# A change to a kernel

A Trainium2 kernel in Tile. Each change is traced through the code before it is run; then its result is given, and at the end why.

## The inputs

From the reference program:

~~~python
D_MODEL = 1024
BATCH = 1
SEQ = 256
DEPTH = 2
D_MIX = D_MODEL
D_RG = D_MIX // 2
RG_BLOCKS = 8
RG_BLOCK_W = D_RG // RG_BLOCKS
CONV_W = 4
RG_C = 8.0
GLA_HEADS = 4
GLA_VD = D_MIX - D_RG
GLA_KD = GLA_VD // 2
GLA_DK = GLA_KD // GLA_HEADS
GLA_DV = GLA_VD // GLA_HEADS
GLA_RANK = 16
GLA_TAU = 16.0
GLA_CHUNK = 64
D_IN = 2 * D_RG + 2 * GLA_KD + 2 * GLA_VD + GLA_RANK
D_FF = 2816
N_EXPERTS = 8
TOP_K = 2
N_DENSE = (DEPTH + 1) // 2
N_MOE = DEPTH // 2
EPS = 1e-6
CHUNK = 64
Q_BLOCK = 128
MLA_HEADS = 8
Q_LORA = 384
KV_LORA = 256
QK_NOPE = 64
QK_ROPE = 32
V_HEAD = 64
ROPE_THETA = 10000.0
MLSTM_HEADS = 8
MLSTM_HEAD_DIM = 64
MLSTM_W = MLSTM_HEADS * MLSTM_HEAD_DIM
MLSTM_CONV = 4
FFN_CONV = 3
MLA_W = MLA_HEADS * V_HEAD
IN_SIZES = (Q_LORA, KV_LORA, QK_ROPE,
            MLSTM_W, MLSTM_W, MLSTM_W, MLSTM_W,
            MLSTM_HEADS, MLSTM_HEADS,
            D_MODEL, D_MODEL)
IN_COLS = sum(IN_SIZES)
_drawn_inputs = setup_inputs
def setup_inputs(seed=0):
    out = dict(first_inputs(seed))
    for name, value in second_inputs(seed + 1).items():
        if name != "x":
            out[name + "_2"] = value
    return out
def setup_inputs(seed=0):
    import zlib
    import numpy as np
    out = dict(_drawn_inputs(seed))
    spreads = {}
    factors = {'rg_conv_b': 4.186,
     'rg_ba': 8.0,
     'rg_bx': 8.0,
     'gla_bg': 3.702,
     'gla_norm_g': 3.716,
     'norm_mix_w_2': 8.0,
     'q_norm_w_2': 8.0,
     'kv_norm_w_2': 8.0,
     'mlstm_conv_b_2': 64.0,
     'mlstm_head_norm_w_2': 8.0,
     'norm_ffn_w_2': 5.994,
     'ffn_conv_b_2': 6.382,
     'final_norm_w_2': 8.128}
    for name, (base, spread) in spreads.items():
        noise = np.random.default_rng([zlib.crc32(name.encode()), seed]).standard_normal(out[name].shape)
        drawn = base * np.exp(spread * noise) if base else spread * noise
        out[name] = __import__('jax').numpy.asarray(drawn.astype(out[name].dtype))
    for name, factor in factors.items():
        out[name] = (out[name] * factor).astype(out[name].dtype)
    return out
~~~

## The kernel

This version passes the check below. Parts that the changes do not touch are left out, as marked.

~~~python
# ... lines 1 to 4 stand in the diff
F32 = mybir.dt.float32
F32R = mybir.dt.float32r
I32 = mybir.dt.int32
U32 = mybir.dt.uint32
AF = mybir.ActivationFunctionType
ALU = mybir.AluOpType
AX = mybir.AxisListType
PSUM = bass.MemoryType.PSUM
P = 128
D = 1024
S = 256
KC = 8
EPS = 1e-6
DFF = 2816
NEXP = 8
# ... lines 20 to 26 stand in the diff
def constants():
    blocks, off = [], 0
    def put(name, a):
        nonlocal off
        full = np.zeros((P, a.shape[1]), np.float32)
        full[: a.shape[0]] = a
        CONST_COLS[name] = (off, a.shape[1])
        off += a.shape[1]
        blocks.append(full)
# ... lines 36 to 39 left out
    same = (i[:, None] // 64) == (i[None, :] // 64)
# ... lines 41 to 43 left out
    put("slots", np.tile(i[None, :] + 1, (P, 1)))
    put("experts", np.tile(np.arange(8)[None, :], (P, 1)))
# ... lines 46 to 58 left out
    first = (i % 32) < 16
    put("sgn_q", np.where(first, 1.0, -1.0)[:, None])
    put("sgn_k", np.where((i < 96) == first, -1.0, 1.0)[:, None])
    return np.concatenate(blocks, 1).astype(np.float32)
constants()
NCONST = sum(n for _, n in CONST_COLS.values())
class Kern:
    KP = 2
    def __init__(self, tc, A, out, ctx, dbg=None):
# ... lines 68 to 72 left out
        self.xp = pool("acts", bufs=1)
        self.ps = pool("psum", bufs=4, space=PSUM)
        self.uid = 0
        self.extra, self.turn, self.ahead = None, 0, []
    def nm(self, s):
        self.uid += 1
        return f"{s}_{self.uid}"
    def t(self, pool, shape, tag, dt=F32, bufs=None):
        kw = {} if bufs is None else {"bufs": bufs}
# ... lines 82 to 87 stand in the diff
    def tick(self):
        self.credit += self.rate
        while self.credit >= 1:
            self.credit -= 1
            if next(self.ada_it, "end") == "end":
                self.rate = self.credit = 0
    def stage(self, shape):
        n = NWS + (NEXTRA if self.extra else 0)
        self.turn = (self.turn + 1) % n
# ... lines 97 to 99 left out
    def halves(self, shape):
        return [self.t(self.wp, shape, n, F32R, NWH) for n in ("wh", "wl")]
    def wload(self, src, kc, n):
        if self.ahead:
            return self.ahead.pop(0)
        self.tick()
        f = self.stage((P, kc, n))
        h, l = self.halves((P, kc, n))
        self.nc.sync.dma_start(out=f, in_=src.rearrange("(k p) n -> p k n", p=P))
        self.nc.scalar.copy(h, f)
        self.nc.vector.tensor_tensor(l, f, h, ALU.subtract)
        return h, l
    def pieces(self, src, nk, c0, n):
        k = 0
        while k < nk:
            kc = min(self.KP * 512 // n, nk - k)
            h, l = self.wload(src[k * P:(k + kc) * P, c0:c0 + n], kc, n)
            for j in range(kc):
                yield k + j, h[:, j], l[:, j]
            k += kc
    def mm3(self, out, a, b, start, stop):
        mm = self.nc.tensor.matmul
        mm(out, lhsT=a[0], rhs=b[0], start=start, stop=False)
        mm(out, lhsT=a[0], rhs=b[1], start=False, stop=False)
        mm(out, lhsT=a[1], rhs=b[0], start=False, stop=stop)
    def wstat(self, src, c0, n, hT, nk=KC, tag="mm"):
        nt = n // P
        banks = [self.bank(tag, (P, 2, S)) for _ in range((nt + 1) // 2)]
        for k, wh, wl in self.pieces(src, nk, c0, n):
            for c in range(nt):
                cs = slice(c * P, (c + 1) * P)
                last = k == nk - 1 and (c % 2 == 1 or c == nt - 1)
                self.mm3(banks[c // 2][:, c % 2], (wh[:, cs], wl[:, cs]),
                         (hT[0][:, k, :], hT[1][:, k, :]), k == 0 and c % 2 == 0, last)
        return banks
    def xstat(self, src, c0, n, hT, nk=KC, tag="mm"):
        banks = [self.bank(tag) for _ in range(2)]
        for k, wh, wl in self.pieces(src, nk, c0, n):
            for t in range(2):
                ts = slice(t * P, (t + 1) * P)
                self.mm3(banks[t][:, :n], (hT[0][:, k, ts], hT[1][:, k, ts]), (wh, wl), k == 0, k == nk - 1)
        return banks
    def split(self, h, l, src):
        self.nc.scalar.copy(h, src)
        self.nc.vector.tensor_tensor(l, src, h, ALU.subtract)
    def split_scaled(self, h, l, src, w):
        self.nc.scalar.activation(h, src, AF.Copy, scale=w)
        self.nc.vector.scalar_tensor_tensor(l, src, w, h, op0=ALU.mult, op1=ALU.subtract)
    def transpose(self, out, in_):
        n = in_.shape[0]
        self.nc.tensor.transpose(out, in_, self.ident[:n, :n])
    def setup(self):
# ... lines 152 to 164 left out
        self.rp = self.ctx.enter_context(self.tc.tile_pool(name="rows", bufs=2))
        def columns(specs, tag, eng, pre=None):
            total = sum(n for _, _, n in specs)
            rows = self.t(self.rp, (P, P), "rows")
            r = 0
            for _, ap, n in specs:
                eng.dma_start(out=rows[r:r + n, :], in_=ap)
                r += n
            if pre is not None:
                pre()
            ps = self.bank("mm")
            self.transpose(ps[:, :total], rows[:total, :])
            cols = self.t(self.cp, (P, total), tag)
            nc.vector.tensor_copy(cols, ps[:, :total])
            r = 0
            for name, _, n in specs:
                self.col[name] = cols[:, r:r + n]
                r += n
# ... lines 183 to 189 left out
        self.XT = self.t(self.xp, (P, KC, S), "XT")
        def load_x():
# ... lines 192 to 196 left out
            columns([(("ada_b", 0), v(A["ada_b"][0]), 48), (("ada_b", 1), v(A["ada_b"][1]), 48),
                     (("norm_mix_g", 0), v(A["norm_mix_g"][0]), 8), (("norm_mix_g", 1), v(A["norm_mix_g"][1]), 8)],
                    "cols_b", nc.sync)
            for b in range(4):
                ps = self.bank("mm", (P, 2, S))
# ... lines 202 to 205 left out
                nc.scalar.copy(self.XT[:, 2 * b:2 * b + 2], ps)
        self.load_x = load_x
        def soon():
            specs = []
            for i in range(2):
# ... lines 211 to 213 left out
                specs.append((("rg_conv_w", i), v2(A["rg_conv_w"][i]), 16))
            columns(specs, "cols_1", nc.scalar)
# ... lines 216 to 220 left out
        self.rw = self.t(self.cp, (P, KC, NEXP), "rw")
        def later():
            nc.gpsimd.dma_start(out=self.rw, in_=A["router_w"][0].rearrange("(k p) e -> p k e", p=P))
            specs = []
            for i in range(2):
# ... lines 226 to 228 left out
                specs.append((("mlstm_conv_w_2", i), v2(A["mlstm_conv_w_2"][i]), 32))
            columns(specs, "cols_2", nc.gpsimd)
            columns([(("ada_b", 2), v(A["ada_b_2"][0]), 48), (("ada_b", 3), v(A["ada_b_2"][1]), 48),
                     ("final_g", v(A["final_g"]), 8), ("final_norm_w_2", v(A["final_norm_w_2"]), 8)], "cols_3", nc.gpsimd)
            for i in range(2):
                columns([(("ffn_conv_w_2", i, 0), v(A["ffn_conv_w_2"][i, 0]), 44),
                         (("ffn_conv_w_2", i, 1), v(A["ffn_conv_w_2"][i, 1]), 44)], f"cols_f{i}a", nc.gpsimd)
                columns([(("ffn_conv_w_2", i, 2), v(A["ffn_conv_w_2"][i, 2]), 44),
                         (("ffn_conv_b_2", i), v(A["ffn_conv_b_2"][i]), 44)], f"cols_f{i}b", nc.gpsimd)
        self.later = later
    def operand(self, shape=(P, 4, S)):
        return [self.t(self.xp, shape, "y4", F32R, 4) for _ in range(2)]
    def scr(self, shape, dt=F32):
        return self.t(self.xp, shape, "nrm", dt, 6)
    def softplus8(self, pool, lam):
        nc = self.nc
        n = lam.shape[1]
        tmp = [self.t(pool, (P, n), f"sp{j}") for j in range(6)]
        z, w, w2, acc, m, r = tmp
        nc.scalar.activation(z, lam, AF.Abs)
        nc.scalar.activation(z, z, AF.Exp, scale=-1.0)
# ... lines 250 to 252 left out
        nc.vector.tensor_tensor(w2, w, w, ALU.mult)
        nc.vector.memset(acc, 1.0 / 17)
        for d in (15, 13, 11, 9, 7, 5, 3, 1):
            nc.vector.tensor_tensor(acc, acc, w2, ALU.mult)
# ... lines 257 to 259 left out
        nc.vector.tensor_scalar(acc, acc, 2.0, None, op0=ALU.mult)
        nc.vector.tensor_tensor(acc, acc, m, ALU.add)
        res = self.t(self.cp, (P, n), self.nm("sp8"))
        nc.vector.tensor_scalar(res, acc, 8.0, None, op0=ALU.mult)
        return res
    def ada_unit(self, i, grp):
# ... lines 266 to 268 left out
        acc = self.t(self.xp, (P, D), "ada", bufs=2)
        for k in range(KC):
            f = self.stage((P, D))
            nc.sync.dma_start(out=f, in_=w[k * P:(k + 1) * P, grp * D:(grp + 1) * D])
            cc = c[:, k:k + 1]
            if k == 0:
                nc.vector.tensor_scalar(acc, f, cc, None, op0=ALU.mult)
            else:
                nc.vector.scalar_tensor_tensor(acc, f, cc, acc, op0=ALU.mult, op1=ALU.add)
            if k == 3:
                self.ada_finish()
            yield
        self.ada_open = (i, grp, acc)
    def ada_finish(self):
        if self.ada_open is None:
            return
        nc = self.nc
        i, grp, acc = self.ada_open
        self.ada_open = None
        li = i % 2
        ps = self.bank("mm")
        for k in range(KC):
            nc.tensor.matmul(ps[:, k:k + 1], lhsT=acc[:, k * P:(k + 1) * P], rhs=self.one_col,
                             start=(k == 0), stop=(k == KC - 1))
        m = self.modcol(i, grp)
        nc.vector.tensor_tensor(m, ps[:, :KC], self.col["ada_b", i][:, grp * 8:grp * 8 + 8], ALU.add)
        if grp in (1, 4):
            g = self.col[(("norm_mix_g", "norm_ffn_g") if i < 2 else ("norm_mix_w_2", "norm_ffn_w_2"))[grp // 4], li]
            nc.vector.scalar_tensor_tensor(m, m, 1.0, g, op0=ALU.add, op1=ALU.mult)
    def ada_all(self, start=0):
        self.mod = [self.t(self.cp, (P, 48), f"modt{i}") for i in range(4)]
        for i in range(start, 4):
# ... lines 301 to 306 stand in the diff
    def need(self, i, *grps):
        while not {(i, g) for g in grps} <= self.ada_done:
            next(self.ada_it, None)
        if self.ada_open is not None and self.ada_open[:2] in {(i, g) for g in grps}:
            self.ada_finish()
    def rstd(self, ss, n, count, tag="rstd"):
        nc = self.nc
        v = self.t(self.xp, (P, n), tag + "v", bufs=4)
        nc.vector.tensor_scalar(v, ss, 1.0 / count, EPS, op0=ALU.mult, op1=ALU.add)
        r = self.t(self.xp, (P, n), tag, bufs=4)
        nc.gpsimd.tensor_tensor(r, v, self.nhalf[:, :n], ALU.pow)
        return r
    def token_rms(self):
        nc = self.nc
        ps = self.bank("mm")
        for k in range(KC):
            sq = self.t(self.xp, (P, S), "sq", bufs=3)
            nc.scalar.activation(sq, self.XT[:, k], AF.Square)
            for t in range(2):
                nc.tensor.matmul(ps[:, t:t + 1], lhsT=sq[:, t * P:(t + 1) * P], rhs=self.one_col,
                                 start=(k == 0 and t == 0), stop=(k == KC - 1 and t == 1))
        return self.rstd(ps[:, 0:2], 2, D, tag="rstd2")
# ... lines 329 to 332 left out
    def bcast(self, r):
        nc = self.nc
        ps = self.bank("mm")
# ... lines 336 to 339 left out
    def double_norm(self, g, gsc):
        nc = self.nc
        w = self.t(self.cp, (P, KC, 2), "onesg")
        nc.vector.memset(w[:, :, 0], 1.0)
        nc.vector.tensor_tensor(w[:, :, 1], g, g, ALU.mult)
        gg = self.t(self.cp, (P, KC), "gscg")
        nc.vector.tensor_tensor(gg, g, gsc, ALU.mult)
        ps = self.bank("mm", (P, 2, 2))
        for k in range(KC):
            sq = self.t(self.xp, (P, S), "sq", bufs=3)
            nc.scalar.activation(sq, self.XT[:, k], AF.Square)
            for t in range(2):
                nc.tensor.matmul(ps[:, :, t], lhsT=sq[:, t * P:(t + 1) * P], rhs=w[:, k],
                                 start=(k == 0 and t == 0), stop=(k == KC - 1 and t == 1))
        v1, v2 = self.t(self.xp, (P, 2), "ss1", bufs=1), self.t(self.xp, (P, 2), "ss2", bufs=1)
        nc.vector.tensor_scalar(v1, ps[:, 0], 1.0 / D, EPS, op0=ALU.mult, op1=ALU.add)
        nc.vector.scalar_tensor_tensor(v2, v1, EPS * D, ps[:, 1], op0=ALU.mult, op1=ALU.add)
        r1, r2 = [self.t(self.xp, (P, 2), "rstd2", bufs=4) for _ in range(2)]
        nc.vector.tensor_scalar(v2, v2, 1.0 / D, None, op0=ALU.mult)
# ... lines 359 to 361 left out
        def apply():
            for k in range(KC):
                nc.vector.scalar_tensor_tensor(self.XT[:, k], self.XT[:, k], g[:, k:k + 1], rb1, op0=ALU.mult, op1=ALU.mult)
        return gg, rb2, apply
    def norm_mod(self, sh, gsc, rb=None):
        nc = self.nc
        rb = self.token_rstd() if rb is None else rb
        h = self.t(self.xp, (P, KC, S), "hTh", F32R)
        l = self.t(self.xp, (P, KC, S), "hTl", F32R)
        for q in range(2):
            f = self.scr((P, 4, S))
            for j in range(4):
                k = q * 4 + j
                nc.vector.scalar_tensor_tensor(f[:, j], self.XT[:, k], gsc[:, k:k + 1], rb, op0=ALU.mult, op1=ALU.mult)
                nc.scalar.activation(h[:, k], f[:, j], AF.Identity, bias=sh[:, k:k + 1])
                nc.vector.scalar_tensor_tensor(l[:, k], f[:, j], sh[:, k:k + 1], h[:, k], op0=ALU.add, op1=ALU.subtract)
        return h, l
    def residual(self, acc, gate):
        for k in range(KC):
            self.nc.vector.scalar_tensor_tensor(self.XT[:, k], acc[k // 2][:, k % 2], gate[:, k:k + 1], self.XT[:, k],
                                                op0=ALU.mult, op1=ALU.add)
    def final_norm(self, g, dst=None):
        nc = self.nc
        rb = self.token_rstd()
        for k in range(KC):
# ... lines 387 to 401 left out
    def down(self, acc, src, r0, nk, aT, first, last):
        for k in range(0, nk, self.KP):
            kc = min(self.KP, nk - k)
            for n in range(2):
                wh, wl = self.wload(src[r0 + k * P:r0 + (k + kc) * P, n * 512:(n + 1) * 512], kc, 512)
                for c in range(4):
                    cs = slice(c * P, (c + 1) * P)
# ... lines 409 to 412 left out
    def hybrid(self, i, hT, mp):
        nc, A, col = self.nc, self.A, self.col
        w_in = A["w_in"][i]
        T = lambda shape, tag, dt=F32, bufs=None: self.t(mp, shape, tag, dt, bufs)
# ... lines 417 to 432 left out
        ps = self.bank("acc")
# ... lines 434 to 437 left out
        ps = self.bank("acc", (P, 2, S))
# ... lines 439 to 445 left out
        nc.scalar.activation(ax, ax, AF.Exp, scale=-1.0)
        nc.scalar.activation(ax, ax, AF.Ln, bias=self.one_col)
# ... lines 448 to 455 left out
        nc.scalar.activation(e1, d1, AF.Exp, scale=1.0 / 16)
        nc.scalar.activation(e2, d1, AF.Exp, scale=-1.0 / 16)
        nc.scalar.activation(e3, B, AF.Exp, scale=1.0 / 16)
        nc.scalar.activation(d2, d2, AF.Exp, scale=1.0 / 16)
# ... lines 460 to 485 left out
        ps = self.bank("acc", (P, 4, P))
# ... lines 487 to 491 left out
        st = {}
# ... lines 493 to 561 left out
        nc.scalar.activation(a_, r_, AF.Exp, scale=-1.0)
# ... lines 563 to 578 left out
    def swiglu(self, hT, fp):
        nc, A = self.nc, self.A
        w1, w3, w2 = A["ffn_w1"][0], A["ffn_w3"][0], A["ffn_w2"][0]
        groups = [(g * 512, min(512, DFF - g * 512)) for g in range((DFF + 511) // 512)]
        acc = None
        pend = None
        for c0, n in groups + [(None, 0)]:
            cur = None
            if c0 is not None:
                h1 = self.wstat(w1, c0, n, hT)
# ... lines 589 to 593 left out
                h3 = self.wstat(w3, c0, n, hT)
                aH, aL = self.operand((P, n // P, S))
# ... lines 596 to 598 left out
                cur = (c0, n, aH, aL)
            if acc is None:
                acc = self.acc_banks()
            if pend is not None:
                p0, pn, pH, pL = pend
                self.down(acc, w2, p0, pn // P, (pH, pL), p0 == 0, p0 + pn == DFF)
            pend = cur
        return acc
    def router_prep(self, sh, gsc):
        nc, rw = self.nc, self.rw
        rwg, rc = self.t(self.cp, (P, KC, NEXP), "rwg"), self.t(self.cp, (P, NEXP), "rc")
        nc.vector.tensor_tensor(rwg, rw, gsc[:, :, None].to_broadcast([P, KC, NEXP]), ALU.mult)
        ps = self.bank("mm")
        for k in range(KC):
            nc.tensor.matmul(ps[:, :NEXP], lhsT=sh[:, k:k + 1].to_broadcast([P, P]), rhs=rw[:, k],
                             start=(k == 0), stop=(k == KC - 1))
        nc.vector.tensor_copy(rc, ps[:, :NEXP])
        return rwg, rc
    def moe(self, sh, gsc, router, pools, mid):
        nc, A = self.nc, self.A
        w1, w3, w2 = A["moe_w1"][0], A["moe_w3"][0], A["moe_w2"][0]
        gate = self.modcol(1, 5)
        mo, ep, experts = pools
        T = lambda shape, tag, dt=F32, bufs=None: self.t(mo, shape, tag, dt, bufs)
        ss = T((P, 2, 2), "ss")
        rows = {}
        for q in range(2):
            for t in range(2):
                ps = rows[t, q] = self.bank("mm")
                for j in range(4):
                    self.transpose(ps[:, j * P:(j + 1) * P], self.XT[:, q * 4 + j, t * P:(t + 1) * P])
                sq = self.t(self.xp, (P, 512), "tmp", bufs=1)
                nc.scalar.activation(sq, ps, AF.Square, accum_out=ss[:, t, q:q + 1])
        rwg, rc = router
        ps = self.bank("acc", (P, 2, NEXP))
        for k in range(KC):
            for t in range(2):
                nc.tensor.matmul(ps[:, t], lhsT=self.XT[:, k, t * P:(t + 1) * P], rhs=rwg[:, k],
                                 start=(t == 0 and k == 0), stop=(t == 1 and k == KC - 1))
        total = T((P, 2), "total")
        nc.vector.tensor_tensor(total, ss[:, :, 0], ss[:, :, 1], ALU.add)
        r = self.rstd(total, 2, D, tag="rstd2")
        lg = T((P, 2, NEXP), "lg")
# ... lines 642 to 649 left out
        sel, gates, oh = T((P, 2, NEXP), "sel"), T((P, 2, NEXP), "gates"), T((P, 2, NEXP), "oh")
        ids = self.c["experts"][:, None, :].to_broadcast([P, 2, NEXP])
        nc.vector.tensor_tensor(sel, ids, mf[:, :, 0:1].to_broadcast([P, 2, NEXP]), ALU.is_equal)
        nc.vector.tensor_tensor(oh, ids, mf[:, :, 1:2].to_broadcast([P, 2, NEXP]), ALU.is_equal)
        both = T((P, 2, NEXP), "both")
        nc.vector.tensor_tensor(both, sel, oh, ALU.add)
        ps = self.bank("acc", (P, 2, NEXP))
# ... lines 657 to 659 left out
        pos = T((P, 2, NEXP), "pos")
        placed = nc.vector.scalar_tensor_tensor(pos, ps, 1.0, both, op0=ALU.add, op1=ALU.mult).ins
        htH, htL = (self.t(self.xp, (P, 2, D), n, F32R) for n in ("hTh", "hTl"))
        for (t, q), ps in rows.items():
            cs = slice(q * 512, (q + 1) * 512)
            self.split(htH[:, t, cs], htL[:, t, cs], ps)
        with self.tc.issue_after(placed):
# ... lines 667 to 671 left out
            nc.vector.tensor_tensor(ex, ex, rs, ALU.mult)
            for t in range(2):
                nc.vector.tensor_scalar(gates[:, t], sel[:, t], rs[:, t:t + 1], None, op0=ALU.mult)
                nc.vector.scalar_tensor_tensor(gates[:, t], oh[:, t], ex[:, t:t + 1], gates[:, t], op0=ALU.mult, op1=ALU.add)
        ps = self.bank("acc")
        for t in range(2):
            nc.tensor.matmul(ps[:, :NEXP], lhsT=self.ones, rhs=both[:, t], start=(t == 0), stop=(t == 1))
        cnt, cnti = T((P, 1), "cnt"), T((P, 1), "cnti", I32)
# ... lines 680 to 813 stand in the diff
                    nc.sync.dma_start(out=w[:, :, :n], in_=src.rearrange("(k p) n -> p k n", p=P))
                    return w
                for c0, n in groups:
                    out = []
                    for w in (w1, w3):
                        ps = self.bank("mm")
                        for k in range(0, KC, 2):
                            wt = load(w[e][k * P:(k + 2) * P, c0:c0 + n], n)
                            for j in range(2):
                                nc.tensor.matmul(ps[:, :n], lhsT=x[:, k + j], rhs=wt[:, j, :n],
                                                 start=(k + j == 0), stop=(k + j == KC - 1))
                        out.append(ps)
                    s = self.t(fp, (P, 512), "fs")
                    nc.scalar.activation(s[:, :n], out[0][:, :n], AF.Silu)
                    nc.vector.tensor_tensor(s[:, :n], out[1][:, :n], s[:, :n], ALU.mult)
                    ps = self.bank("mm", (P, 4, P))
                    nk = n // P
                    for j in range(nk):
                        self.transpose(ps[:, j], s[:, j * P:(j + 1) * P])
                    a = self.t(fp, (P, 4, P), "fa")
                    nc.vector.tensor_copy(a[:, :nk], ps[:, :nk])
                    for k in range(0, nk, 2):
                        for h in range(2):
                            wt = load(w2[e][c0 + k * P:c0 + (k + 2) * P, h * 512:(h + 1) * 512], 512)
# ... lines 838 to 853 stand in the diff
        nc.vector.tensor_scalar(ang, pf, C["inv"], None, op0=ALU.mult)
        magic = 12582912.0
        res = []
        for phase in (0.0, 0.25):
            n, r = (b1[:, 2], b2[:, 0]) if phase else (b2[:, 1], b2[:, 2])
            nc.vector.tensor_scalar(n, ang, 1.0 / TWO_PI, phase, op0=ALU.mult, op1=ALU.add)
            nc.vector.tensor_scalar(n, n, magic, None, op0=ALU.add)
            nc.vector.tensor_scalar(n, n, -magic, None, op0=ALU.add)
# ... lines 862 to 872 left out
            res.append(r)
        sn, cs = res
        nc.vector.tensor_copy(self.rot["c"], cs)
        nc.vector.tensor_scalar(self.rot["s"], sn, C["sgn_k"], None, op0=ALU.mult)
        nc.vector.tensor_copy(self.rot["q"][64:96], cs[64:96])
        nc.vector.tensor_scalar(self.rot["q"][96:128], sn[96:128], C["sgn_q"][96:128], None, op0=ALU.mult)
    def chan_norm(self, F, n, count, w, H, L):
        nc = self.nc
        sq = self.scr((P, n, S))
        nc.scalar.activation(sq, F, AF.Square)
        ps = self.bank("acc")
# ... lines 884 to 890 left out
        self.split(H, L, F)
    def mixer2(self, i, hT, mp):
        nc, A, col = self.nc, self.A, self.col
        w_in = A["w_in_2"][i]
        T = lambda shape, tag, dt=F32, bufs=None: self.t(mp, shape, tag, dt, bufs)
        E8 = lambda dt=F32: T((P, 8, S), "e8", dt, 4)
        E4 = lambda shape, dt=F32: self.t(self.xp, shape, "nrm", dt, 6)
        gb = T((40, 1), "gb")
        gw = self.stage((P, KC, 40))
# ... lines 900 to 904 left out
        gh, gl = self.halves((P, KC, 40))
        self.split(gh, gl, gw)
        pgate = self.bank("acc")
        for k in range(KC):
            self.mm3(pgate[:40, :S], (gh[:, k], gl[:, k]), (hT[0][:, k], hT[1][:, k]), k == 0, k == KC - 1)
        b1 = self.wstat(w_in, 0, 512, hT)
        Fq, Fk = E4((P, 3, S)), E4((P, 2, S))
        (qH, qL), (vH, vL) = self.operand((P, 3, S)), self.operand((P, 2, S))
        nc.scalar.copy(Fq[:, 0:2], b1[0])
        nc.vector.tensor_copy(Fq[:, 2], b1[1][:, 0])
        nc.vector.tensor_copy(Fk[:, 0], b1[1][:, 1])
        b2 = self.wstat(w_in, 512, 256, hT)
        kr = E4((32, S))
        nc.scalar.copy(Fk[:, 1], b2[0][:, 0])
        nc.vector.tensor_copy(kr, b2[0][:32, 1])
# ... lines 920 to 924 left out
        def conv(g):
            bs = self.wstat(w_in, 672 + g * 512, 512, hT)
            for b in range(2):
                for j in range(2):
                    c = g * 4 + b * 2 + j
                    nc.scalar.activation(mqk[:, c], bs[b][:, j], AF.Identity, bias=cb[:, c:c + 1], scale=cw[:, 24 + c:25 + c])
                for j in range(2):
                    c = g * 4 + b * 2 + j
                    x, u = bs[b][:, j], mqk[:, c]
# ... lines 934 to 940 left out
        G, R = E4((8, 4, S)), E4((8, 4, S))
        ig, lf, Bc, Mx = G[:, 0], G[:, 1], G[:, 2], G[:, 3]
        tmp, mn = R[:, 0], R[:, 1]
# ... lines 944 to 946 left out
        nc.scalar.activation(tmp, tmp, AF.Exp, scale=-1.0)
        nc.scalar.activation(tmp, tmp, AF.Ln, bias=self.one_col[:8])
# ... lines 949 to 955 left out
        for n in range(4):
            cs = slice(n * 64, (n + 1) * 64)
# ... lines 958 to 960 left out
        wi, fl, ws, nM = R[:, 0], R[:, 1], R[:, 2], R[:, 3]
# ... lines 962 to 967 left out
        ps = self.bank("acc", (P, 2, 4, 8))
# ... lines 969 to 974 left out
        ps = self.bank("acc", (P, 4, 4))
# ... lines 976 to 1001 left out
        for g in range(2):
            wh, wl = self.wload(A["w_ukv_2"][i][:, g * 512:(g + 1) * 512], 2, 512)
            for b in range(2):
                ps = self.bank("acc", (P, 2, S))
                for hh in range(2):
                    cs = slice((b * 2 + hh) * P, (b * 2 + hh + 1) * P)
# ... lines 1008 to 1020 left out
        ps = self.bank("acc", (P, 2, S))
# ... lines 1022 to 1096 left out
        st = [T((P, 4, 65), f"st{n}") for n in range(3)]
# ... lines 1098 to 1111 left out
        for t in range(2):
# ... lines 1113 to 1132 left out
            for q in range(2):
                pi = self.bank("acc", (P, 4, 65))
                r = slice(q * 64, q * 64 + 64)
                for n in (2 * t, 2 * t + 1):
                    half = slice((n % 2) * 64, (n % 2) * 64 + 64)
# ... lines 1138 to 1165 left out
            for c in range(4):
                self.split_scaled(ylH[:, c, ts], ylL[:, c, ts], ps[:, c], hw[:, c:c + 1])
        gm = E8()
        for g in range(2):
            bs = self.wstat(w_in, 2736 + g * 512, 512, hT)
            for b in range(2):
                nc.scalar.activation(gm[:, g * 4 + b * 2:g * 4 + b * 2 + 2], bs[b], AF.Sigmoid)
        for g in range(2):
            bs = self.wstat(A["w_br_mla_2"][i], g * 512, 512, (ymH, ymL), nk=4)
            for b in range(2):
                c = slice(g * 4 + b * 2, g * 4 + b * 2 + 2)
                nc.vector.tensor_tensor(gm[:, c], bs[b], gm[:, c], ALU.mult)
        mgs = []
        for g in range(2):
# ... lines 1180 to 1183 left out
            mgs.append(mg)
        mH, mL = E8(F32R), E8(F32R)
        for g in range(2):
            mg = mgs[g]
            bs = self.wstat(A["w_br_mlstm_2"][i], g * 512, 512, (ylH, ylL), nk=4)
            for b in range(2):
                c = slice(g * 4 + b * 2, g * 4 + b * 2 + 2)
                nc.vector.tensor_tensor(mg[:, b * 2:b * 2 + 2], bs[b], mg[:, b * 2:b * 2 + 2], ALU.mult)
                nc.vector.tensor_tensor(gm[:, c], gm[:, c], mg[:, b * 2:b * 2 + 2], ALU.add)
                self.split(mH[:, c], mL[:, c], gm[:, c])
        acc = self.acc_banks()
        self.down(acc, A["w_out_2"][i], 0, 8, (mH, mL), True, True)
        return acc
    def conv_ffn(self, i, hT, fp):
        nc, A, col = self.nc, self.A, self.col
        wu, wd = A["ffn_w_up_2"][i], A["ffn_w_down_2"][i]
        groups = [(g * 512, min(512, DFF - g * 512)) for g in range((DFF + 511) // 512)]
        taps = [col["ffn_conv_w_2", i, j] for j in range(3)]
        cb = col["ffn_conv_b_2", i]
        acc, pend = None, None
        def conv(c0, n, tile):
            banks = self.wstat(wu, c0, n, hT)
            for b in range((n // P + 1) // 2):
                cs = range(2 * b, min(2 * b + 2, n // P))
                for c in cs:
                    k = c0 // P + c
                    nc.scalar.activation(tile[:, c], banks[b][:, c % 2], AF.Identity, bias=cb[:, k:k + 1],
                                         scale=taps[2][:, k:k + 1])
                for c in cs:
                    k = c0 // P + c
# ... lines 1214 to 1218 left out
        for c0, n in groups + [(None, 0)]:
            cur = None
            if c0 is not None:
                ua = self.t(fp, (P, n // P, S), "ua", bufs=2)
                uv = self.t(fp, (P, n // P, S), "uv", bufs=2)
                conv(c0, n, ua)
                nc.scalar.activation(ua, ua, AF.Gelu_apprx_tanh)
                conv(DFF + c0, n, uv)
                aH, aL = self.operand((P, n // P, S))
                nc.vector.tensor_tensor(ua, ua, uv, ALU.mult)
                self.split(aH, aL, ua)
                cur = (c0, n, aH, aL)
            if acc is None:
                acc = self.acc_banks()
            if pend is not None:
                p0, pn, pH, pL = pend
                self.down(acc, wd, p0, pn // P, (pH, pL), p0 == 0, p0 + pn == DFF)
            pend = cur
        return acc
    def run(self, stop=None, block2_only=False):
# ... lines 1239 to 1245 stand in the diff
        rb = self.token_rstd()
        if block2_only:
            self.soon()
            self.later()
        moe, experts = ExitStack(), ExitStack()
        for i in range(0 if not block2_only else 2, 2):
            self.need(i, 0, 1)
            hT = self.norm_mod(self.modcol(i, 0), self.modcol(i, 1), rb=rb if i == 0 else None)
# ... lines 1254 to 1256 left out
            with self.tc.tile_pool(name=f"mix{i}", bufs=1) as mp:
                rg, gl = self.hybrid(i, hT, mp)
            if i == 1:
                mo = moe.enter_context(self.tc.tile_pool(name="moe", bufs=1))
                ep = experts.enter_context(self.tc.tile_pool(name="experts", bufs=2))
# ... lines 1262 to 1265 left out
            if i == 1:
                self.extra, self.turn, self.rate = ep, TURN, 0
                ahead = [self.wload(A[w][0][0][k * P:(k + 2) * P, :512], 2, 512) for w, k in PRE]
# ... lines 1269 to 1275 left out
                self.later()
            self.need(i, 3, 4)
            if i == 0:
                self.rate = RATES[1]
                hT = self.norm_mod(self.modcol(i, 3), self.modcol(i, 4))
                with self.tc.tile_pool(name=f"ffn{i}", bufs=1) as fp:
                    acc = self.swiglu(hT, fp)
                    self.need(i, 5)
# ... lines 1284 to 1290 stand in the diff
            if stop == f"xf{i}":
                return
        if stop == "x1":
            self.final_norm(self.col["final_g"])
            return
        for i in range(2, 4):
            self.need(i, 0, 1)
            if i == 2 and not block2_only:
# ... lines 1299 to 1306 left out
            with self.tc.tile_pool(name=f"mix{i}", bufs=1) as mp:
# ... lines 1308 to 1315 left out
            with self.tc.tile_pool(name=f"ffn{i}", bufs=1) as fp:
                acc = self.conv_ffn(i - 2, hT, fp)
# ... lines 1318 to 1322 left out
def build(tc, A, out, dbg=None, stop=None):
    with ExitStack() as ctx:
# ... lines 1325 to 1327 left out
def kernel(**inputs):
    import concourse.bacc as bacc
    import concourse.tile as tile
    from concourse.bass_utils import run_bass_kernel_spmd
# ... lines 1332 to 1337 left out
    out = nc.dram_tensor("out_0_dram", (1, S, D), F32, kind="ExternalOutput").ap()
# ... lines 1339 to 1342 left out
~~~

## The check

Each version is built for the chip and then run in the instruction-level simulator with its race detector on. The run must end, and the outputs must be finite and agree with the reference within bounds. A version can fail by a data race, a semaphore race, a deadlock, NaN or inf, wrong values, a read of memory that it has not written, or a refusal by the build. The simulator fills memory that was never written with NaN and refuses most reads of bytes that still belong to an earlier tile. Tile gives a tile its slot at its first write; tiles of one tag take their slots in the order in which the code first writes them, while other ready work may be reordered; a deadlock over slots is found when the kernel is built.

## Change 1, to the kernel above

~~~diff
--- before.py
+++ after.py
@@ -1,4 +1,4 @@
-from contextlib import ExitStack, nullcontext
+from contextlib import ExitStack, contextmanager
 import numpy as np
 import concourse.bass as bass
 from concourse import mybir
@@ -20,7 +20,9 @@
 TWO_PI = 6.283185307179586
 CONST_COLS = {}
 TURN = 13
-COLL = 2560
+MID = (6, 1)
+LA = 5
+ORD = [mybir.EngineType.Activation, mybir.EngineType.DVE, mybir.EngineType.PE]
 PRE = [('moe_w1',0),('moe_w1',2),('moe_w1',4),('moe_w1',6),('moe_w3',0),('moe_w3',2)]
 NWS, NEXTRA, NWH = 5, 9, 6
 RATES = [0.85, 0.9, 0.6, 0.5, 0.35, 0.4, 0.2]
@@ -82,6 +84,18 @@
         return pool.tile(list(shape), dt, tag=tag, name=self.nm(tag), **kw)
     def bank(self, tag="mm", shape=(P, 512)):
         return self.ps.tile(list(shape), F32, tag=tag, name=self.nm(tag))
+    @contextmanager
+    def ordered(self, before, engines):
+        traced = self.nc.cur_bb.bb.instructions
+        last = traced[-1]
+        yield
+        start = next(k for k in reversed(range(len(traced))) if traced[k] is last) + 1
+        for ins in traced[start:]:
+            if ins.engine in engines:
+                if ins.engine in before:
+                    self.tc.add_manual_dep(ins, before[ins.engine], mybir.DependencyInfo(
+                        mybir.DependencyClass.NoSync, mybir.DependencyReason.DATA))
+                before[ins.engine] = ins.name
     def save(self, name, tile_ap):
         if name in self.dbg:
             self.nc.sync.dma_start(out=self.dbg[name], in_=tile_ap)
@@ -301,6 +315,8 @@
             for grp in (1, 0, 2, 4, 3, 5):
                 yield from self.ada_unit(i, grp)
                 self.ada_done.add((i, grp))
+                if self.ada_pause:
+                    yield
         self.ada_finish()
     def modcol(self, i, grp):
         return self.mod[i][:, grp * 8:grp * 8 + 8]
@@ -680,134 +696,192 @@
         nc.vector.tensor_reduce(cnt, ps[:, :NEXP], AX.X, ALU.max)
         nc.vector.tensor_copy(cnti, cnt)
         def select(pool, e, base):
-            mr = self.t(pool, (P, 2, P), "pmr", F32R, bufs=2)
+            mr, m = self.t(pool, (P, 2, P), "pmr", F32R, bufs=2), self.t(pool, (P, 2, P), "pm", bufs=2)
             for t in range(2):
                 nc.vector.tensor_scalar(mr[:, t], self.c["slots"], float(base), pos[:, t, e:e + 1],
                                         op0=ALU.add, op1=ALU.is_equal)
-            m = self.t(pool, (P, 2, P), "pm", bufs=2)
             nc.vector.tensor_copy(m, mr)
+            return mr, m
+        def dispatch(pool, e, m, dt):
             ps = self.bank("mm")
             for t in range(2):
                 nc.tensor.matmul(ps[:, 0:1], lhsT=m[:, t], rhs=r[:, t:t + 1], start=(t == 0), stop=False)
                 nc.tensor.matmul(ps[:, 1:2], lhsT=m[:, t], rhs=gates[:, t, e:e + 1], start=False, stop=(t == 1))
             sg = self.t(pool, (P, 2), "sgate", bufs=2)
             nc.vector.tensor_copy(sg, ps[:, 0:2])
-            return mr, m, sg
-        def gather(mr, sr, sink):
-            for q in range(2):
-                ps = self.bank("mm")
-                for t in range(2):
-                    for z, part in enumerate((htH, htL)):
-                        nc.tensor.matmul(ps, lhsT=mr[:, t], rhs=part[:, t, q * 512:(q + 1) * 512],
-                                         start=(t == 0 and z == 0), stop=(t == 1 and z == 1))
-                g = self.scr((P, 512))
-                nc.scalar.activation(g, ps, AF.Copy, scale=sr)
-                ps = self.bank("mm", (P, 4, P))
-                for j in range(4):
-                    self.transpose(ps[:, j], g[:, j * P:(j + 1) * P])
-                sink(q, ps)
-        def scatter(pool, m, dt):
-            ps = self.bank("mm", (P, 2, P))
+            ps = self.bank("mm")
             for t in range(2):
-                self.transpose(ps[:, t], m[:, t])
-            mT = self.t(pool, (P, 2, P), "pmT", dt, bufs=2)
-            nc.vector.tensor_copy(mT, ps)
-            return mT.rearrange("p a b -> p (a b)")
-        def combine(mT, parts, h):
-            for b in (2 * h, 2 * h + 1):
-                ps = self.bank("mm", (P, 2, S))
-                for j in range(2):
-                    cs = slice((b % 2 * 2 + j) * P, (b % 2 * 2 + j + 1) * P)
-                    for z, part in enumerate(parts):
-                        nc.tensor.matmul(ps[:, j], lhsT=part[:, cs], rhs=mT, start=(j == 0 and z == 0),
-                                         stop=(j == 1 and z == len(parts) - 1))
-                for j in range(2):
-                    k = b * 2 + j
-                    nc.vector.scalar_tensor_tensor(self.XT[:, k], ps[:, j], gate[:, k:k + 1], self.XT[:, k],
-                                                   op0=ALU.mult, op1=ALU.add)
+                self.transpose(ps[:, t * P:(t + 1) * P], m[:, t])
+            mT = self.t(pool, (P, S), "pmT", dt, bufs=3)
+            nc.vector.tensor_copy(mT, ps[:, :S])
+            return mT, sg
+        def gather(q, mr, sg):
+            ps = self.bank("acc")
+            for t in range(2):
+                for z, part in enumerate((htH, htL)):
+                    nc.tensor.matmul(ps, lhsT=mr[:, t], rhs=part[:, t, q * 512:(q + 1) * 512],
+                                     start=(t == 0 and z == 0), stop=(t == 1 and z == 1))
+            g = self.t(self.xp, (P, 512), "tmp", bufs=1)
+            nc.scalar.activation(g, ps, AF.Copy, scale=sg[:, 0:1])
+            return g
+        def turned(q, g, x):
+            ps = self.bank("acc", (P, 4, P))
+            for j in range(4):
+                self.transpose(ps[:, j], g[:, j * P:(j + 1) * P])
+            for j in range(4):
+                k = q * 4 + j
+                nc.scalar.activation(x[:, j], ps[:, j], AF.Identity, bias=sh[:, k:k + 1], scale=gsc[:, k:k + 1])
+        def combine(mT, parts, b):
+            ps = self.bank("mm", (P, 2, S))
+            for j in range(2):
+                k = b * 2 + j
+                for z, part in enumerate(parts):
+                    nc.tensor.matmul(ps[:, j], lhsT=part[:, k * P:(k + 1) * P], rhs=mT, start=(j == 0 and z == 0),
+                                     stop=(j == 1 and z == len(parts) - 1))
+            for j in range(2):
+                k = b * 2 + j
+                nc.vector.scalar_tensor_tensor(self.XT[:, k], ps[:, j], gate[:, k:k + 1], self.XT[:, k],
+                                               op0=ALU.mult, op1=ALU.add)
         groups = [(g * 512, min(512, DFF - g * 512)) for g in range((DFF + 511) // 512)]
-        cur, pend = {}, None
-        def collect(e):
-            mr, m, sg = select(ep, e, 0)
-            xH, xL = self.operand((P, KC, P))
-            def sink(q, ps):
-                x = self.scr((P, 4, P))
-                for j in range(4):
-                    k = q * 4 + j
-                    nc.scalar.activation(x[:, j], ps[:, j], AF.Identity, bias=sh[:, k:k + 1], scale=gsc[:, k:k + 1])
-                self.split(xH[:, q * 4:q * 4 + 4], xL[:, q * 4:q * 4 + 4], x)
-            gather(mr, sg[:, 0:1], sink)
-            cur[e] = dict(x=(xH, xL), mT=scatter(ep, m, F32R), sg=sg[:, 1:2])
-        def first(w, e, c0, n):
-            xH, xL = cur[e]["x"]
-            ps = self.bank("mm")
-            for k, wh, wl in self.pieces(w[e], KC, c0, n):
-                self.mm3(ps[:, :n], (xH[:, k], xL[:, k]), (wh, wl), k == 0, k == KC - 1)
-            return ps
-        def columns(e, c0, n, s):
+        steps = []
+        ex_ = [dict() for _ in range(NEXP + 1)]
+        def work(fn, *args):
+            steps.append((lambda: fn(*args),))
+        def first(w, e, g, key):
+            c0, n = groups[g]
+            kc = self.KP * 512 // n
+            def use(k, wh, wl):
+                E = ex_[e]
+                if k == 0:
+                    E[key, g] = self.bank("mm")
+                xH, xL = E["x"]
+                for j in range(kc):
+                    self.mm3(E[key, g][:, :n], (xH[:, k + j], xL[:, k + j]), (wh[:, j], wl[:, j]),
+                             k + j == 0, k + j == KC - 1)
+            return [(lambda wh, wl, k=k: use(k, wh, wl), w[e][k * P:(k + kc) * P, c0:c0 + n], kc, n)
+                    for k in range(0, KC, kc)]
+        def gated(e, g):
+            n = groups[g][1]
+            E = ex_[e]
+            s = E["s", g] = self.scr((P, 512))
+            nc.scalar.activation(s[:, :n], E.pop(("h1", g))[:, :n], AF.Silu)
+        def product(e, g):
+            n = groups[g][1]
+            s = ex_[e]["s", g]
+            nc.vector.tensor_tensor(s[:, :n], ex_[e].pop(("h3", g))[:, :n], s[:, :n], ALU.mult)
+        def columns(e, g):
+            s = ex_[e].pop(("s", g))
             ps = self.bank("mm", (P, 4, P))
-            nk = n // P
+            nk = groups[g][1] // P
             for j in range(nk):
                 self.transpose(ps[:, j], s[:, j * P:(j + 1) * P])
             aH, aL = self.scr((P, 4, P), F32R), self.scr((P, 4, P), F32R)
             self.split(aH[:, :nk], aL[:, :nk], ps[:, :nk])
-            return aH, aL
-        def second(e, c0, n, aH, aL):
+            ex_[e]["a", g] = aH, aL
+        def second(e, g):
+            c0, n = groups[g]
             nk = n // P
-            if c0 == 0:
-                cur[e]["acc"] = [self.bank("acc") for _ in range(2)]
-            acc = cur[e]["acc"]
-            for k in range(0, nk, self.KP):
-                for h in range(2):
-                    wh, wl = self.wload(w2[e][c0 + k * P:c0 + (k + self.KP) * P, h * 512:(h + 1) * 512], self.KP, 512)
-                    for j in range(self.KP):
-                        self.mm3(acc[h], (aH[:, k + j], aL[:, k + j]), (wh[:, j], wl[:, j]),
-                                 c0 == 0 and k + j == 0, c0 + n == DFF and k + j == nk - 1)
-            out = []
-            for h in range(2) if c0 + n == DFF else ():
-                oH, oL = self.scr((P, 512), F32R), self.scr((P, 512), F32R)
-                self.split_scaled(oH, oL, acc[h], cur[e]["sg"])
-                out.append((cur[e]["mT"], (oH, oL), h))
-            return out
-        def finish(out):
-            for o in out:
-                combine(*o)
-            out.clear()
-        rows_out = []
-        collect(0)
+            def use(k, h, wh, wl):
+                E = ex_[e]
+                if "acc" not in E:
+                    E["acc"] = [self.bank("acc") for _ in range(2)]
+                aH, aL = E["a", g]
+                for j in range(self.KP):
+                    self.mm3(E["acc"][h], (aH[:, k + j], aL[:, k + j]), (wh[:, j], wl[:, j]),
+                             c0 == 0 and k + j == 0, c0 + n == DFF and k + j == nk - 1)
+            return [(lambda wh, wl, k=k, h=h: use(k, h, wh, wl),
+                     w2[e][c0 + k * P:c0 + (k + self.KP) * P, h * 512:(h + 1) * 512], self.KP, 512)
+                    for k in range(0, nk, self.KP) for h in range(2)]
+        def result(e):
+            E = ex_[e]
+            oH, oL = self.scr((P, D), F32R), self.scr((P, D), F32R)
+            for h, acc in enumerate(E.pop("acc")):
+                hs = slice(h * 512, (h + 1) * 512)
+                self.split_scaled(oH[:, hs], oL[:, hs], acc, E["sg"][:, 1:2])
+            E["o"] = oH, oL
+        def add(e, *bs):
+            for b in bs:
+                combine(ex_[e]["mT"], ex_[e]["o"], b)
+        def collect(e, step):
+            E = ex_[e]
+            if step == 0:
+                E["m"] = select(ep, e, 0)
+            elif step == 1:
+                E["mT"], E["sg"] = dispatch(ep, e, E["m"][1], F32R)
+                E["g"] = gather(0, E["m"][0], E["sg"])
+                E["x"] = self.operand((P, KC, P))
+            else:
+                q = step - 2
+                x = self.t(self.xp, (P, 4, P), "ada", bufs=2)
+                turned(q, E["g"], x)
+                if q == 0:
+                    E["g"] = gather(1, E["m"][0], E["sg"])
+                self.split(E["x"][0][:, q * 4:q * 4 + 4], E["x"][1][:, q * 4:q * 4 + 4], x)
+        prev = None
         for e in range(NEXP):
-            if e == 4:
+            more = e + 1 < NEXP
+            for g in range(len(groups)):
+                ps1, ps3 = first(w1, e, g, "h1"), first(w3, e, g, "h3")
+                half = len(ps1) // 2
+                if g == 1 and more:
+                    work(collect, e + 1, 1)
+                if g == 2 and e:
+                    work(add, e - 1, 2, 3)
+                steps += ps1[:half]
+                if prev:
+                    work(columns, *prev)
+                steps += ps1[half:]
+                work(gated, e, g)
+                if g == 1 and more:
+                    work(collect, e + 1, 2)
+                steps += ps3
+                work(product, e, g)
+                if g == 1 and more:
+                    work(collect, e + 1, 3)
+                if g == 0 and more:
+                    work(collect, e + 1, 0)
+                if g == 1 and e:
+                    work(add, e - 1, 0, 1)
+                if prev:
+                    steps += second(*prev)
+                if g == 0 and e:
+                    work(result, e - 1)
+                prev = (e, g)
+                if (e, g) == MID:
+                    MIDAT = len(steps)
+        work(columns, *prev)
+        steps += second(*prev)
+        work(result, NEXP - 1)
+        work(add, NEXP - 1, 0, 1, 2, 3)
+        for step in range(4):
+            collect(0, step)
+        loads = [st[1:] for st in steps if len(st) > 1]
+        ready, at = [], 0
+        before = {}
+        for part in (steps[:MIDAT], steps[MIDAT:]):
+            with self.ordered(before, ORD):
+                for st in part:
+                    if len(st) == 1:
+                        st[0]()
+                        continue
+                    while len(ready) < min(at + LA + 1, len(loads)):
+                        ready.append(self.wload(*loads[len(ready)]))
+                    st[0](*ready[at])
+                    ready[at] = None
+                    at += 1
+            if mid:
                 mid()
-            for c0, n in groups:
-                with self.tc.issue_after(placed) if e == 0 and c0 == 0 else nullcontext():
-                    h1 = first(w1, e, c0, n)
-                    s = self.scr((P, 512))
-                    nc.scalar.activation(s[:, :n], h1[:, :n], AF.Silu)
-                if pend is not None:
-                    part = columns(*pend)
-                finish(rows_out)
-                h3 = first(w3, e, c0, n)
-                nc.vector.tensor_tensor(s[:, :n], h3[:, :n], s[:, :n], ALU.mult)
-                if c0 == COLL and e + 1 < NEXP:
-                    collect(e + 1)
-                if pend is not None:
-                    rows_out = second(*pend[:3], *part)
-                pend = (e, c0, n, s)
-        finish(rows_out)
-        finish(second(*pend[:3], *columns(*pend)))
+                mid = None
         self.extra = None
         experts.close()
         count = nc.values_load(cnti[0:1, 0:1], min_val=0, max_val=S)
         with self.tc.tile_pool(name="spill", bufs=2) as fp, self.tc.If(count > P):
             for e in range(NEXP):
-                mr, m, sg = select(fp, e, P)
+                mr, m = select(fp, e, P)
+                mT, sg = dispatch(fp, e, m, F32)
                 x = self.t(fp, (P, KC, P), "fx")
-                def sink(q, ps):
-                    for j in range(4):
-                        k = q * 4 + j
-                        nc.scalar.activation(x[:, k], ps[:, j], AF.Identity, bias=sh[:, k:k + 1], scale=gsc[:, k:k + 1])
-                gather(mr, sg[:, 0:1], sink)
-                mT = scatter(fp, m, F32)
+                for q in range(2):
+                    turned(q, gather(q, mr, sg), x[:, q * 4:q * 4 + 4])
                 acc = [self.bank("acc") for _ in range(2)]
                 def load(src, n):
                     w = self.t(fp, (P, 2, 512), "fw")
@@ -838,16 +912,17 @@
                             for j in range(2):
                                 nc.tensor.matmul(acc[h], lhsT=a[:, k + j], rhs=wt[:, j], start=(c0 == 0 and k + j == 0),
                                                  stop=(c0 + n == DFF and k + j == nk - 1))
+                rows = self.scr((P, D))
                 for h in range(2):
-                    o = self.t(fp, (P, 512), "fs")
-                    nc.scalar.activation(o, acc[h], AF.Copy, scale=sg[:, 1:2])
-                    combine(mT, (o,), h)
+                    nc.scalar.activation(rows[:, h * 512:(h + 1) * 512], acc[h], AF.Copy, scale=sg[:, 1:2])
+                for b in range(4):
+                    combine(mT, (rows,), b)
     def rotary(self):
         nc = self.nc
         C = self.c
         self.rot = {n: self.t(self.cp, (P, S), "rot_" + n) for n in ("q", "c", "s")}
-        pi_ = self.scr((P, S), I32)
-        b1, b2 = self.scr((P, 3, S)), self.scr((P, 3, S))
+        pi_ = self.t(self.xp, (P, S), "tmp", I32, 1)
+        b1, b2 = (self.t(self.xp, (P, 3, S), "ada", bufs=2) for _ in range(2))
         pf, ang = b1[:, 0], b1[:, 1]
         nc.gpsimd.dma_start(out=pi_, in_=self.A["positions_2"].to_broadcast([P, S]))
         nc.vector.tensor_copy(pf, pi_)
@@ -1239,7 +1314,7 @@
         A = self.A
         self.setup()
         self.ada_done = set()
-        self.ada_open = None
+        self.ada_open, self.ada_pause = None, False
         self.rate = self.credit = 0
         self.ada_it = self.ada_all(2 if block2_only else 0)
         self.load_x()
@@ -1284,7 +1359,9 @@
                     self.residual(acc, self.modcol(i, 5))
             else:
                 self.need(i, 5)
+                self.ada_pause = True
                 self.need(2, 0, 1)
+                self.ada_pause = False
                 self.rate = 0
                 self.moe(self.modcol(i, 3), self.modcol(i, 4), router, (mo, ep, experts), mid=self.rotary)
                 moe.close()
~~~

### Trace

1. Hunks in order.
- Imports, constants: `MID = (6, 1)`, `LA = 5`, `ORD` replace `COLL`.
- `ordered`: NoSync edges chain ACT, DVE and PE instructions in traced order.
- `ada_all`: one extra `yield` after a finished unit while `ada_pause` is set.
- `moe`: `dispatch` is split from `select`; "pmT" gets 3 slots; `gather` and `turned` use "acc" banks and "tmp"; the gathered `x` uses "ada"; results become (P, D) "nrm" tiles; loads run `LA` ahead; `mid()` moves behind step (6, 1).
- Spill branch: same helpers, `rows` in "nrm".
- `rotary`: `pi_` goes to "tmp" (1 slot), `b1` and `b2` to "ada" (2 slots).
- `run`: `ada_pause` is set only around `need(2, 0, 1)`.

2. Do the look-ahead loads fit "wh"/"wl" (`NWH` = 6)? `len(ready) < min(at + LA + 1, len(loads))`: at 0, loads 0 to 5 pop from `self.ahead`. They are w1 k = 0, 2, 4, 6 and w3 k = 0, 2, the order of `PRE`. At 1, load 6 takes the slot of load 0, whose matmuls are already traced. At any `at`, six pairs are live. For n = 256, `kc` = 4, two loads, `half` = 1, 4 KiB each. Six fit six.

3. PSUM. "mm": `h1` and the `columns` bank overlap; `gated` frees `h1` before `h3`. `dispatch` and `combine` banks are read at once, so at most 3 of 4 are live. "acc": the pair of expert e opens in `second(e, 0)` at the end of (e, 1) and is read by `result(e)` at (e+1, 0). `gather` and `turned` run in (e, 1) before the pair opens. Each group has `start=` on its first matmul in the bank only. The new PSUM readers are ACT and DVE, both legal.

4. Expert-pool tags at (e, 1). `mT(e+1)` is written while `mT(e-1)` waits for `add(e-1, 2, 3)` at (e, 2): three live, `bufs=3`. `sg(e-1)` is last read by `result` at (e, 0), so `sg(e)` and `sg(e+1)` fill 2 slots. `mr(e+1)` lives from (e, 0) to (e, 1). "y4": `x(e)` and `x(e+1)`, 4 of 4, `x(e-1)` dead since (e-1, 5). All counts hold. Growth is 1 KiB for "pmT"; the total cannot be formed.

5. "nrm" (6): in (e, 1) `oH`, `oL` of e-1, `aH`, `aL` and one `s` give 5. "tmp": `turned(0, E["g"], x)` reads the first `g` before `gather(1, ...)` writes the second. `collect(7, 3)` precedes `MIDAT`, so `pi_` finds the slot free.

6. Values. `combine` reads `part[:, k * P:(k + 1) * P]` with `k = b * 2 + j` = 0 to 7; `result` writes both 512-column halves before `add`. Blocks 0, 1 and 2, 3 are each added once, and expert 7 adds all four at the end. `mT` keeps column order t·128. The spill branch writes both halves of `rows` before four combines. The sums match the old ones.

7. "ada" has 2 slots. `collect` needs one at a time. `rotary` needs both together: `pf, ang = b1[:, 0], b1[:, 1]`, and for phase 0 `n = b2[:, 1]` is written from `ang`. So `b2` must be written while `b1` is live. Is any `acc` of `ada_unit` still open when `moe` starts?

8. Count of `next` calls. A unit yields 8 times; the call that marks unit m done is number 8m + 1, and without the pause it also runs k = 0 of the next unit, `tensor_scalar(acc, f, cc, ...)`, which takes an "ada" slot. The order (1, 0, 2, 4, 3, 5) makes (2, 0) unit 14, done at call 113. The pause acts only if call 113 falls inside `need(2, 0, 1)`. If `tick` has reached 113 earlier, `while not {...} <= self.ada_done` never iterates, `ada_pause` is never tested, and a partly summed `acc` stays live.

9. Calls before `moe`.
- `need(0, 3, 4)`: unit 5, at least call 41.
- `swiglu` at `RATES[1]` = 0.9: w1 and w3 take 5·4 + 2 = 22 loads each, `down` 22; 66 · 0.9 = 59.4, so at least call 100 with 0.4 credit.
- Layer 1 input projection: 2560 of the 2576 columns at 256 × 512 per load give 20 loads.
- Layer 1 output projection, 1024 × 1024: 8 loads.
The `wstat`/`down` calls of the last two items are left out; the counts follow from the shapes and the load size.

10. Do those 8 loads tick before `self.extra, self.turn, self.rate = ep, TURN, 0`? `PRE` holds 6 pairs in 6 slots, read only in `moe`, which needs the residual of the output projection. Tiles of one tag are written in code order, so a projection load traced after `PRE` could never get a slot. They therefore precede `PRE` and the zeroing line directly above it: 28 ticks.

11. Staying at or below call 112 needs 100.4 + 28·rate < 113, a rate under 0.45. The line that sets the rate for layer 1's mixer is left out. The printed values that can apply in sequence are the standing 0.9 (call 125) and the next entry 0.6 (100.4 + 16.8, call 117). At 117, unit (2, 2) has run k = 0 to 4; at 125, unit (2, 4) is open. A check on the method: 17 + 28 · 0.85 = 40.8, next to the 41 that `need(0, 3, 4)` demands, which agrees with 28 loads per mixer. With `self.rate = 0` nothing advances the unit during `moe`, so one "ada" slot is held.

12. Following it through. `collect` cycles through the other slot, `b1` takes it at `mid()`, and `b2` waits. `b1` is released only after reads that also write `b2`. The open `acc` is released by its remaining `scalar_tensor_tensor` steps and `ada_finish`, all traced after `tc.If(count > P)`. If these are scheduled only behind `rotary`, neither slot comes free: a cycle over slots, found at build. In the old code `b1` and `b2` sat in "nrm", so an open `acc` cost nothing.

13. Remaining places. `add_manual_dep(ins, before[...])` points from the later instruction to the earlier one, so the chains follow traced order, in which steps 2 to 5 found enough slots. The removed `issue_after(placed)` was ordering only; data dependencies remain with Tile. After the pause the generator resumes at the next unit, and `need` still calls `ada_finish` for an open (2, 0).

14. Weighing. The expert pipeline closes on slots, banks and indices. The open point is "ada": two slots, two `rotary` tiles, and a pause that works only if call 113 has not yet happened. The count from the printed loads and rates puts the generator at about call 117 or later; only a rate below 0.45 in layer 1 would avoid it. A space refusal from the extra 1 KiB is possible but ranks lower. The forecast is a slot deadlock reported at build.

Verdict before the run: it deadlocks (chance of passing: 30 in 100).

### Result

The version passed the check.

## Why change 1 passed

A near version deadlocked:

~~~text
DeadlockException: Deadlock detected!
Tile pmT_1161_6401 (needed by I-6402, InstTensorCopy from kernel.py::714) is waiting for a slot of tag 'pmT' of pool 'experts' (bufs=2); all of that tag's slots are held by pmT_869_5288, pmT_908_5439.
Tile wx_1230_6665 (needed by I-6668, InstDMACopy from kernel.py::122) is waiting for a slot of tag 'wx' of pool 'experts' (bufs=9); all of that tag's slots are held by wx_1166_6412, wx_1170_6425, wx_1176_6446, wx_1179_6458, wx_1187_6491, wx_1212_6593, wx_1215_6605, wx_1220_6631, wx_1224_6644.
[cut]
~~~

From that version to this one (the hunks that bear on the fault; 8 others are left out):

~~~diff
--- before.py
+++ after.py
@@ -705,13 +706,14 @@
             ps = self.bank("mm")
             for t in range(2):
-                nc.tensor.matmul(ps[:, S:S + 1], lhsT=m[:, t], rhs=r[:, t:t + 1], start=(t == 0), stop=False)
-                nc.tensor.matmul(ps[:, S + 1:S + 2], lhsT=m[:, t], rhs=gates[:, t, e:e + 1], start=False, stop=False)
+                nc.tensor.matmul(ps[:, 0:1], lhsT=m[:, t], rhs=r[:, t:t + 1], start=(t == 0), stop=False)
+                nc.tensor.matmul(ps[:, 1:2], lhsT=m[:, t], rhs=gates[:, t, e:e + 1], start=False, stop=(t == 1))
             sg = self.t(pool, (P, 2), "sgate", bufs=2)
+            nc.vector.tensor_copy(sg, ps[:, 0:2])
+            ps = self.bank("mm")
             for t in range(2):
                 self.transpose(ps[:, t * P:(t + 1) * P], m[:, t])
-            nc.vector.tensor_copy(sg, ps[:, S:S + 2])
-            mT = self.t(pool, (P, 2, P), "pmT", dt, bufs=2)
-            nc.vector.tensor_copy(mT.rearrange("p a b -> p (a b)"), ps[:, :S])
-            return mT.rearrange("p a b -> p (a b)"), sg
+            mT = self.t(pool, (P, S), "pmT", dt, bufs=3)
+            nc.vector.tensor_copy(mT, ps[:, :S])
+            return mT, sg
         def gather(q, mr, sg):
             ps = self.bank("acc")
~~~

The tightest point is tag "pmT". The rule is Tile's slot rule: a tile gets its slot at its first write, and a slot frees only after its last use.

`work(collect, e + 1, 1)` opens group 1 of expert e and writes `mT(e+1)`. There `mT(e-1)` still waits for `work(add, e - 1, 0, 1)` and `work(add, e - 1, 2, 3)`, and `mT(e)` waits for the next expert. Three tiles are live, first at e = 1, and `bufs=3` holds them.

The near version had `bufs=2`: "pmT_1161_6401 … all of that tag's slots are held by pmT_869_5288, pmT_908_5439", likely experts 0 and 1 blocking expert 2. `ordered` chains ACT, DVE and PE, each in traced order. In the printed schedule the `combine` matmuls that free the slot follow, on PE, `mm3` matmuls whose `wl` halves come from `wload` subtractions that stand behind that copy on DVE. The 'wx' wait is likely a consequence, since the `wload` subtractions queue behind the stalled copy. The message is cut, so other waits are not excluded.

"ada" holds: `rotary` needs `b1` and `b2` together, and the build found no cycle. If (2, 0) is still unfinished there, the extra `yield` stops `need(2, 0, 1)` before the next unit writes its `acc`.

On a chip. No chip run of this version is shown, and a pass in the simulator leaves that open.

The trace in hindsight. Steps 1 to 7 recount correctly, and step 4 closed the real "pmT" risk. Step 12 went wrong: even with an `acc` open, its remaining steps do not wait for `rotary`, and other ready work may be reordered while `b2` waits. The line setting layer 1's rate is left out, so step 11 rested on a guess. `RATES` also prints 0.35, 0.4 and 0.2, all under the step's own bound of 0.45. The 28 loads of steps 9 and 10 were inferred from shapes for calls that are not printed. Whether the rate and the load count were right cannot be told from the printed lines.

The printed code left the point open. `ada_pause` brackets only `self.need(2, 0, 1)` and acts only if (2, 0) is unfinished there. `self.rate = 0` follows it. In that case the pause leaves no `acc` open, and nothing printed shows the generator at or past call 113 before that `need`. Step 12's cycle and step 14's ranking did not hold: the build found no cycle.

To carry over. When a change reorders an expert pipeline under forced engine order, count the live tiles of each tag at the point where the next expert's tile is first written, and compare that count with `bufs`. A deadlock forecast should not rest on a rate or load count whose line is left out.
